# A change to a kernel

A Trainium2 kernel in Tile. Each change is traced through the code before it is run; then its result is given, and at the end why.

## The inputs

From the reference program:

~~~python
D_MODEL = 1024
BATCH = 1
SEQ = 512
DEPTH = 2
N_EVEN = (DEPTH + 1) // 2
N_ODD = DEPTH // 2
D_A = D_MODEL // 2
D_B = D_MODEL // 2
CONV_A = 31
CONV_B = 3
D_IN_EVEN = 2 * D_A + 3 * D_B
D_RNN = D_MODEL
RNN_BLOCK = 256
RNN_HEADS = D_RNN // RNN_BLOCK
CONV_C = 4
LRU_C = 8.0
N_EXPERTS = 16
N_EXPERT_GROUPS = 4
EXPERTS_PER_GROUP = N_EXPERTS // N_EXPERT_GROUPS
TOP_K = 2
D_EXPERT = D_MODEL
MOE_BLOCK = 128
LN_EPS = 1e-5
ALPHA = (2.0 * DEPTH) ** 0.25
BETA = (8.0 * DEPTH) ** -0.25
kernel_name = "hybrid_conformer_shortconv_rglru_grouped_moe_deepnorm"
_drawn_inputs = setup_inputs
def setup_inputs(seed: int = 0) -> dict:
    key = jax.random.key(seed)
    ks = jax.random.split(key, 26)
    nrm = lambda k, shape, s: jax.random.normal(k, shape, jnp.float32) * s
    a0 = jax.random.uniform(ks[19], (N_ODD, D_RNN), jnp.float32, 0.9, 0.999)
    s0 = a0 ** (1.0 / LRU_C)
    lam = jnp.log(s0) - jnp.log1p(-s0)
    return {
        "x": nrm(ks[0], (BATCH, SEQ, D_MODEL), 1.0),
        "ln1_g": 1.0 + nrm(ks[1], (DEPTH, D_MODEL), 0.02),
        "ln1_b": nrm(ks[2], (DEPTH, D_MODEL), 0.02),
        "ln2_g": 1.0 + nrm(ks[3], (DEPTH, D_MODEL), 0.02),
        "ln2_b": nrm(ks[4], (DEPTH, D_MODEL), 0.02),
        "even_w_in": nrm(ks[5], (N_EVEN, D_MODEL, D_IN_EVEN), D_MODEL ** -0.5),
        "even_a_dw": nrm(ks[6], (N_EVEN, CONV_A, D_A), CONV_A ** -0.5),
        "even_a_dw_b": nrm(ks[7], (N_EVEN, D_A), 0.02),
        "even_a_ln_g": 1.0 + nrm(ks[8], (N_EVEN, D_A), 0.02),
        "even_a_ln_b": nrm(ks[9], (N_EVEN, D_A), 0.02),
        "even_b_dw": nrm(ks[10], (N_EVEN, CONV_B, D_B), CONV_B ** -0.5),
        "even_w_out": nrm(ks[11], (N_EVEN, D_A + D_B, D_MODEL), BETA * (D_A + D_B) ** -0.5),
        "odd_w_in": nrm(ks[12], (N_ODD, D_MODEL, 2 * D_RNN), D_MODEL ** -0.5),
        "odd_c_dw": nrm(ks[13], (N_ODD, CONV_C, D_RNN), CONV_C ** -0.5),
        "odd_c_dw_b": nrm(ks[14], (N_ODD, D_RNN), 0.02),
        "odd_w_gate_a": nrm(ks[15], (N_ODD, RNN_HEADS, RNN_BLOCK, RNN_BLOCK), RNN_BLOCK ** -0.5),
        "odd_b_gate_a": nrm(ks[16], (N_ODD, RNN_HEADS, RNN_BLOCK), 0.02),
        "odd_w_gate_x": nrm(ks[17], (N_ODD, RNN_HEADS, RNN_BLOCK, RNN_BLOCK), RNN_BLOCK ** -0.5),
        "odd_b_gate_x": nrm(ks[18], (N_ODD, RNN_HEADS, RNN_BLOCK), 0.02),
        "odd_lam": lam,
        "odd_w_out": nrm(ks[20], (N_ODD, D_RNN, D_MODEL), BETA * D_RNN ** -0.5),
        "w_router": nrm(ks[21], (D_MODEL, N_EXPERTS), D_MODEL ** -0.5),
        "b_router": nrm(ks[22], (N_EXPERTS,), 0.01),
        "moe_w1": nrm(ks[23], (DEPTH, N_EXPERTS, D_MODEL, D_EXPERT), D_MODEL ** -0.5),
        "moe_w3": nrm(ks[24], (DEPTH, N_EXPERTS, D_MODEL, D_EXPERT), D_MODEL ** -0.5),
        "moe_w2": nrm(ks[25], (DEPTH, N_EXPERTS, D_EXPERT, D_MODEL), BETA * D_EXPERT ** -0.5),
    }
def setup_inputs(seed=0):
    import zlib
    import numpy as np
    out = dict(_drawn_inputs(seed))
    spreads = {}
    factors = {'even_a_ln_g': 3.03, 'even_a_ln_b': 4.335, 'odd_b_gate_a': 32.962, 'odd_b_gate_x': 8.0}
    for name, (base, spread) in spreads.items():
        noise = np.random.default_rng([zlib.crc32(name.encode()), seed]).standard_normal(out[name].shape)
        drawn = base * np.exp(spread * noise) if base else spread * noise
        out[name] = __import__('jax').numpy.asarray(drawn.astype(out[name].dtype))
    for name, factor in factors.items():
        out[name] = (out[name] * factor).astype(out[name].dtype)
    return out
~~~

## The kernel

This version passes the check below. Parts that the changes do not touch are left out, as marked.

~~~python
import math
from collections import deque
from contextlib import ExitStack
import concourse.bass as bass
import concourse.tile as tile
from concourse import mybir
from concourse.bass import ds
from concourse.masks import make_identity
from concourse._compat import with_exitstack
F32 = mybir.dt.float32
F32R = mybir.dt.float32r
BF = mybir.dt.bfloat16
I32 = mybir.dt.int32
AF = mybir.ActivationFunctionType
OP = mybir.AluOpType
AX = mybir.AxisListType
P = 128
T = 512
NT = T // P
D = 1024
KD = D // P
HALF = 512
E = 16
NG = 4
EPG = E // NG
# ... lines 26 to 33 stand in the diff
    def __init__(self, k, cap):
        self.k, self.cap = k, cap
        self.queue, self.live, self.ready = deque(), deque(), deque()
        self.lead = 0
        self.lo = k.nc.vector
    def plan(self, n, src):
        self.queue.append((n, src))
    def plan_cols(self, w, c):
        self.plan(KD, pt(w)[:, :, c * P:(c + 1) * P])
    def plan_rows(self, w, k):
        self.plan(1, pt(w)[:, k:k + 1])
    def plan_expert(self, w1, w3, w2):
        for h in range(2):
            for k in range(0, KD, 2):
                for w in (w1, w3):
                    self.plan(2, pt(w)[:, k:k + 2, h * HALF:(h + 1) * HALF])
        for k in range(KD):
            self.plan_rows(w2, k)
    def pump(self, cap=None):
        while self.queue and len(self.live) < (self.cap if cap is None else cap):
            n, src = self.queue.popleft()
            raw = self.k.V([P, n, D // n], F32, "raw")
            self.k.nc.sync.dma_start(raw, src)
            self.live.append((n, raw))
    def split(self):
# ... lines 59 to 61 left out
        wh = self.k.V([P, n, D // n], F32R, "wh")
        wl = self.k.V([P, n, D // n], F32R, "wl")
        self.k.nc.scalar.activation(wh, raw, AF.Copy)
        self.lo.tensor_tensor(wl, raw, wh.bitcast(F32), op=OP.subtract)
        self.pump()
        return wh, wl
    def get(self):
        w = self.ready.popleft() if self.ready else self.split()
        while len(self.ready) < self.lead and (self.live or self.queue):
            self.ready.append(self.split())
        return w
class Trunk:
    def __init__(self, ctx, tc, I, out, dbg=None):
        self.tc, self.nc, self.I, self.out = tc, tc.nc, I, out
        self.dbg = dbg or {}
        self.cp = ctx.enter_context(tc.tile_pool(name="consts", bufs=1))
        self.vp = ctx.enter_context(tc.tile_pool(name="vp", bufs=NV))
# ... lines 79 to 83 left out
        self.ws = Stream(self, 4)
# ... lines 85 to 87 left out
    def take(self, pool, shape, dt, s, tag):
# ... lines 89 to 91 left out
        if key not in self.kept:
            self.kept[key] = pool.tile(list(shape), dt, name=self.nm(s), tag=tag)
        return self.kept[key]
    def V(self, shape, dt=F32, s="v"):
        return self.take(self.vp, shape, dt, s, "v")
    def W(self, shape, dt=F32, s="w"):
        return self.take(self.wp, shape, dt, s, "w")
    def bank(self, shape=(P, HALF), s="b"):
        return self.take(self.pp, shape, F32, s, "b")
    def C(self, shape, dt=F32, s="c"):
        n = self.nm(s)
        return self.cp.tile(shape, dt, name=n, tag=n)
    def S(self, shape, dt=F32, s="s", bufs=3):
        return self.sp.tile(shape, dt, name=self.nm(s), tag=s, bufs=bufs)
    def hilo(self, hi, lo, src):
        self.nc.scalar.activation(hi, src, AF.Copy)
        self.nc.vector.tensor_tensor(lo, src, hi.bitcast(F32), op=OP.subtract)
    def consts(self):
# ... lines 110 to 115 stand in the diff
        nc.gpsimd.affine_select(out=self.tri, in_=self.ones, pattern=[[1, P]], compare_op=OP.is_gt,
                                fill=0.0, base=0, channel_multiplier=-1)
        it = self.C([P, P], F32)
        nc.gpsimd.iota(it, pattern=[[1, P]], base=0, channel_multiplier=0,
                       allow_small_or_imprecise_dtypes=True)
        self.iota = self.C([P, P], BF)
        nc.vector.tensor_copy(self.iota, it)
        ip = self.C([P, 1], F32)
        nc.gpsimd.iota(ip, pattern=[[0, 1]], base=0, channel_multiplier=1,
                       allow_small_or_imprecise_dtypes=True)
        self.dum = self.C([P, 2], F32)
        nc.vector.tensor_scalar(self.dum[:, 0:1], ip, float(T), None, op0=OP.add)
        nc.vector.tensor_scalar(self.dum[:, 1:2], self.dum[:, 0:1], -1.0, None, op0=OP.mult)
        self.desc = self.C([P, E], F32)
        nc.vector.tensor_scalar(self.desc, it[:, 0:E], -1.0, float(E), op0=OP.mult, op1=OP.add)
        self.aux = self.C([P, NT, E, 6], BF)
        for t in range(NT):
            nc.gpsimd.memset(self.aux[:, t, :, 0:1], float(t))
        nc.vector.tensor_copy(self.aux[:, :, :, 1:2].rearrange("p t e o -> p (t e o)"),
                              ip[:, 0:1].broadcast_to([P, NT * E]))
        nc.gpsimd.memset(self.aux[:, :, :, 2:3], 1.0)
        self.mhalf = self.C([P, 8], F32)
        nc.vector.memset(self.mhalf, -0.5)
        self.wr = self.C([P, KD, E], F32)
        nc.gpsimd.dma_start(self.wr, pt(self.I["w_router"]))
# ... lines 141 to 155 stand in the diff
            for c in range(4):
                nc.tensor.transpose(ps[:, c], src[:, (c0 + c) * P:(c0 + c + 1) * P], self.ident)
            nc.vector.tensor_copy(res[:, c0:c0 + 4, :], ps[:, :, 0:n])
        return res
    def bcast_rows(self, vec, s):
# ... lines 161 to 193 stand in the diff
        return res
    def mm3(self, ps, pairs):
        nc = self.nc
        n = len(pairs)
        for i, ((ah, al), (bh, bl)) in enumerate(pairs):
            nc.tensor.matmul(ps, ah, bh, start=(i == 0), stop=False)
            nc.tensor.matmul(ps, ah, bl, start=False, stop=False)
        for i, ((ah, al), (bh, bl)) in enumerate(pairs):
            nc.tensor.matmul(ps, al, bh, start=False, stop=(i == n - 1))
    def project_in(self, xT, w):
        wh, wl = w
        ps = self.bank()
        self.mm3(ps, [((wh[:, k], wl[:, k]), xT[k]) for k in range(KD)])
# ... lines 207 to 219 stand in the diff
                for h in range(2):
                    nc.tensor.matmul(self.po[t][h], a, w[:, 0, h * HALF:(h + 1) * HALF],
                                     start=(first and i == 0 and a is mh and w is wh),
                                     stop=(last and i == len(ks) - 1 and w is wl))
    def out_finish(self, t, x, g, b):
        nc = self.nc
        z = self.V([P, D], F32, "z")
        for h, ps in enumerate(self.po.pop(t)):
            sl = slice(h * HALF, (h + 1) * HALF)
            nc.vector.scalar_tensor_tensor(z[:, sl], x[:, sl], ALPHA, ps, op0=OP.mult, op1=OP.add)
        self.layer_norm(z, z, g, b)
        return z
    def plan_even(self):
        self.order0 = []
        for i in range(4):
# ... lines 235 to 249 stand in the diff
            acc = self.bank(s="cv")
            nc.vector.tensor_scalar(acc, av, prm[:, i, W_A + 30:W_A + 31], prm[:, i, B_A:B_A + 1],
                                    op0=OP.mult, op1=OP.add)
            yield
            for s in range(1, 31):
                nc.vector.scalar_tensor_tensor(acc[:, s:], av[:, 0:T - s], prm[:, i, 30 - s:31 - s],
                                               acc[:, s:], op0=OP.mult, op1=OP.add)
                yield
            sb = self.W([P, T], F32, "cacc")
            nc.scalar.activation(sb, acc, AF.Copy)
            self.conv[i] = sb
        def conv_g(i, av):
            acc = self.W([P, T], F32, "cacc")
            nc.scalar.activation(acc, av, AF.Identity, bias=prm[:, i, B_A:B_A + 1],
                                 scale=prm[:, i, W_A + 30:W_A + 31])
            self.conv[i] = acc
            for s in range(1, 31):
                tmp = self.W([P, T], F32, "ctmp")
                nc.scalar.activation(tmp[:, 0:T - s], av[:, 0:T - s], AF.Copy, scale=prm[:, i, 30 - s:31 - s])
                nc.gpsimd.tensor_tensor(acc[:, s:], acc[:, s:], tmp[:, 0:T - s], op=OP.add)
                yield
        def taps(n):
            while n > 0 and (active or todo):
                while todo and len(active) < 2:
                    active.append(todo.popleft())
                g = active.pop(0)
                try:
                    next(g)
                    active.append(g)
                    n -= 1
                except StopIteration:
                    pass
# ... lines 282 to 288 stand in the diff
                i = c - 4
                av = self.W([P, T], F32, "av")
                nc.scalar.activation(av, ps, AF.Sigmoid)
                nc.vector.tensor_tensor(av, av, pend.pop("val"), op=OP.mult)
                if i == 0:
                    side = conv_g(i, av)
                else:
                    todo.append(conv_v(i, av))
            elif c >= 16:
                i = c - 16
                cx = pend.pop("c")
                nc.vector.tensor_tensor(cx, cx, ps, op=OP.mult)
                y = self.W([P, T], F32, "by")
                nc.vector.tensor_scalar(y, cx, prm[:, i, W_B + 2:W_B + 3], None, op0=OP.mult)
                for s in (1, 2):
                    nc.vector.scalar_tensor_tensor(y[:, s:], cx[:, 0:T - s], prm[:, i, W_B + 2 - s:W_B + 3 - s],
# ... lines 305 to 309 left out
            else:
                i = c - 8
                y = pend.pop("y")
                nc.vector.tensor_tensor(y, y, ps, op=OP.mult)
                m = self.V([P, 2, T], F32R, "mixb")
                self.hilo(m[:, 0], m[:, 1], y)
                self.mixb[4 + i] = m
            taps(6)
            for _ in range(2):
                if side is not None and next(side, 0) == 0:
                    side = None
        while side is not None:
            if next(side, 0) == 0:
                side = None
        taps(10 ** 6)
    def even_out(self, prm, x_src, g, b):
        nc = self.nc
        G_A, BE_A = 32, 33
        nt, am = {}, {}
        def norm(t):
# ... lines 330 to 336 stand in the diff
            ps = self.bank([P, 4, P])
            for i in range(4):
                nc.tensor.transpose(ps[:, i], nt[t][:, i * P:(i + 1) * P], self.ident)
            sl = self.W([P, 4, P], F32, "sl")
            for i in range(4):
                nc.scalar.activation(sl[:, i], ps[:, i], AF.Silu,
                                     bias=prm[:, i, BE_A:BE_A + 1], scale=prm[:, i, G_A:G_A + 1])
            am[t] = self.V([P, 2, 4, P], F32R, "mixa")
            self.hilo(am[t][:, 0], am[t][:, 1], sl)
        def mix(k, t):
            if k < 4:
# ... lines 348 to 376 stand in the diff
        for c in (8, 9):
            ws.plan_cols(w_in, c)
        for hp in range(2):
            for w in (I["odd_w_gate_a"], I["odd_w_gate_x"]):
                ws.plan(4, w[0][2 * hp:2 * hp + 2].rearrange("h (k p) n -> p (h k) n", p=P))
            for c in ((10, 11, 12) if hp == 0 else (13, 14, 15)):
                ws.plan_cols(w_in, c)
        for c in range(8):
            ws.plan_cols(w_in, c)
        for k in self.korder(1):
            ws.plan_rows(I["odd_w_out"][0], k)
    def lru_scale(self, lam):
        nc, n = self.nc, KD
        t = self.C([P, 8, n])
# ... lines 391 to 395 left out
        nc.vector.reciprocal(t[:, 4], t[:, 4])
# ... lines 397 to 399 left out
        for c in range(17, 0, -2):
            nc.vector.tensor_tensor(t[:, 6], t[:, 6], t[:, 5], op=OP.mult)
            nc.vector.tensor_scalar(t[:, 6], t[:, 6], 1.0 / c, None, op0=OP.add)
        nc.vector.tensor_tensor(t[:, 6], t[:, 6], t[:, 4], op=OP.mult)
        nc.vector.tensor_scalar(t[:, 7], t[:, 0], 0.0, LRU_C / 2, op0=OP.max, op1=OP.mult)
# ... lines 405 to 489 stand in the diff
        self.acc = self.tc.dram_tile([T + P, D], F32, name=self.nm("acc"))
# ... lines 491 to 497 stand in the diff
        for h in range(2):
            ps = self.bank()
            for i in range(4):
# ... lines 501 to 507 stand in the diff
        for k in range(KD):
            nc.tensor.matmul(self.lg[:, t], xT[:, k], self.wr[:, k], start=(k == 0), stop=(k == KD - 1))
        ax = self.V([P, D], F32, "ax")
        nc.scalar.activation(ax, x1, AF.Copy, scale=ALPHA)
        nc.gpsimd.dma_start(self.acc[t * P:(t + 1) * P], ax)
    def route(self):
        nc, v = self.nc, self.nc.vector
        G4 = NT * NG
        def s(n, w=None, dt=F32):
            nm = self.nm("rt")
            return self.sp.tile([P, NT, n] if w is None else [P, n, w], dt, name=nm, tag=f"rt{n}_{w}_{dt}",
                                bufs={E: 8, 1: 8}.get(n if w is None else 0, 3))
        def b(ap, n):
            return ap.broadcast_to([P, ap.shape[1], n])
# ... lines 522 to 535 left out
        v.tensor_tensor(L, L, b(m, E), op=OP.subtract)
        th = s(E)
        nc.scalar.activation(th, L, AF.Tanh, scale=0.5)
# ... lines 539 to 546 left out
        v.tensor_tensor(pb, pb, b(sm, E), op=OP.mult)
# ... lines 548 to 554 left out
        _, sel = first_max(gs, NG)
# ... lines 556 to 566 left out
        A = s(E)
        v.tensor_tensor(A, a1, a2, op=OP.add)
        ab = s(E, None, BF)
        v.tensor_copy(ab, A)
        ps = self.bank([P, 2, NT, E], "ps")
# ... lines 572 to 584 left out
        v.tensor_tensor(a1, a1, b(m1, E), op=OP.mult)
        v.tensor_tensor(a2, a2, b(m2, E), op=OP.mult)
# ... lines 587 to 593 left out
    def extra_blocks(self):
        nc, v = self.nc, self.nc.vector
        cnt = self.S([P, 4, E], F32, "cnt", bufs=2)
# ... lines 597 to 602 left out
        ni = self.S([P, 1], I32, "ni", bufs=2)
# ... lines 604 to 606 left out
    def slots(self, cols):
        nc, v = self.nc, self.nc.vector
        n = len(cols)
        ps = self.bank([P, n, 6], "sl")
        for i, (pos, aux) in enumerate(cols):
            S = self.W([P, NT, P], BF, "S")
            for t in range(NT):
# ... lines 614 to 620 stand in the diff
        v.scalar_tensor_tensor(sc[:, 0:n, 0:1], sx[:, 0:n, 0:1], float(P), sx[:, 0:n, 1:2], op0=OP.mult, op1=OP.add)
# ... lines 622 to 630 stand in the diff
            out=xe, out_offset=None, in_=self.x1d[:, :],
            in_offset=bass.IndirectOffsetOnAxis(ap=slot[0], axis=0))
        return xe
    def expert_in(self, xe):
        nc = self.nc
        th = self.V([P, KD, P], F32R, "xeh")
        tl = self.V([P, KD, P], F32R, "xel")
        for h in range(2):
            ps = self.bank([P, 4, P])
            for i in range(4):
                k = 4 * h + i
                nc.tensor.transpose(ps[:, i], xe[:, k * P:(k + 1) * P], self.ident)
            self.hilo(th[:, 4 * h:4 * h + 4], tl[:, 4 * h:4 * h + 4], ps)
        return th, tl
    def mm_unit(self, pss, stat, w, first, last):
        nc = self.nc
        wh, wl = w
# ... lines 648 to 654 left out
    def expert(self, xeT, get, hook):
        nc = self.nc
        th, tl = xeT
        xs = [(th[:, k], tl[:, k]) for k in range(KD)]
# ... lines 659 to 672 left out
        for u in range(24):
# ... lines 674 to 681 left out
            else:
                if u == 16:
                    ys = [self.bank(s="y0"), self.bank(s="y1")]
# ... lines 685 to 691 left out
    def scatter(self, ys, slot):
        nc = self.nc
        y = self.V([P, D], F32, "y")
        for h in range(2):
            nc.scalar.activation(y[:, h * HALF:(h + 1) * HALF], ys[h], AF.Identity, scale=slot[2])
        nc.gpsimd.indirect_dma_start(
            out=self.acc[:, :], out_offset=bass.IndirectOffsetOnAxis(ap=slot[1], axis=0),
            in_=y, in_offset=None, compute_op=OP.add)
    def moe(self, layer):
        nc, tc = self.nc, self.tc
        slots, nxt = {}, {}
        def fill(es):
            for e, s in zip(es, self.slots([(self.pos[:, :, e], lambda t, e=e: self.aux[:, t, e])
                                            for e in es])):
                slots[e] = s
        fill([0])
        nxt["xe"] = self.gather(slots[0])
        fill([1, 2, 3])
        nxt[0] = self.expert_in(nxt.pop("xe"))
        self.extra_blocks()
        self.ws.cap = 24
        for e in range(E):
            if e == E - 1:
                with tc.If(self.nextra > 0):
                    it = self.S([P, 1], F32, "it", bufs=1)
                    nc.vector.memset(it, 0.0)
                    self.kept = {}
                    with tc.For_i(0, self.nextra, 1):
                        self.extra(layer, it)
                    self.kept = None
            def hook(u):
                if u == 0 and e + 1 < E:
                    nxt["xe"] = self.gather(slots[e + 1])
                if u == 4 and e % 4 == 1 and e + 3 < E:
                    fill(list(range(e + 3, e + 7)))
                if u == 13 and e + 1 < E:
# ... lines 728 to 737 stand in the diff
        g = self.S([P, 4], F32, "xg", bufs=1)
        v.tensor_scalar(f[:, 0], self.cum, it, None, op0=OP.is_le)
        v.tensor_reduce(g[:, 0:1], f[:, 0], axis=AX.X, op=OP.add)
        v.tensor_tensor(f[:, 0], f[:, 0], self.cum, op=OP.mult)
        v.tensor_reduce(g[:, 1:2], f[:, 0], axis=AX.X, op=OP.max)
        v.tensor_tensor(g[:, 2:3], g[:, 1:2], it, op=OP.subtract)
        v.tensor_scalar(g[:, 2:3], g[:, 2:3], float(P), -float(P + 1), op0=OP.mult, op1=OP.add)
        v.tensor_scalar(it, it, 1.0, None, op0=OP.add)
        ei = self.S([P, 1], I32, "xei", bufs=1)
# ... lines 747 to 749 left out
        v.tensor_scalar(f[:, 1], self.desc, g[:, 3:4], None, op0=OP.is_equal)
        t = self.S([P, NT, E], F32, "xp", bufs=1)
        v.scalar_tensor_tensor(t, self.pos, 1.0, f[:, 1:2].broadcast_to([P, NT, E]), op0=OP.add, op1=OP.mult)
        pos = self.S([P, NT], F32, "xpos", bufs=1)
# ... lines 754 to 762 left out
        slot, = self.slots([(pos, lambda t: a6[:, t])])
        xe = self.gather(slot)
        st = Stream(self, 1)
        st.lead = 0
# ... lines 767 to 769 left out
    def auxT(self):
        t = self.W([P, NT, 6, E], F32, "xat")
        for i in range(NT):
# ... lines 773 to 775 left out
def build(ctx, tc, I, out, dbg=None, stop=None):
    k = Trunk(ctx, tc, I, out, dbg)
    nc = tc.nc
    ctx.enter_context(tc.manual_schedule())
    ws = k.ws
    xt = []
    for t in range(NT):
        x = k.V([P, D], F32, "x")
        nc.sync.dma_start(x, I["x"][0][t * P:(t + 1) * P])
        xt.append(x)
    k.plan_even()
    for layer in range(2):
        for e in range(E):
            ws.plan_expert(I["moe_w1"][layer][e], I["moe_w3"][layer][e], I["moe_w2"][layer][e])
# ... lines 790 to 852 stand in the diff
        'moe_w1', 'moe_w3', 'moe_w2']
_OUT = ((1, 512, 1024), 'float32')
def kernel(**inputs):
    import numpy as _np
    import concourse.bacc as _bacc
# ... lines 858 to 862 left out
    for name in _INS:
        a = _np.ascontiguousarray(inputs[name])
        arrays[f"in_{name}_dram"] = a
        aps[name] = nc.dram_tensor(f"in_{name}_dram", a.shape, _mybir.dt.from_np(a.dtype), kind="ExternalInput").ap()
    shape, dtype = _OUT
    out = nc.dram_tensor("out_0_dram", shape, _mybir.dt.from_np(_np.dtype(dtype)), kind="ExternalOutput").ap()
# ... lines 869 to 872 left out
~~~

## The check

Each version is built for the chip and then run in the instruction-level simulator with its race detector on. The run must end, and the outputs must be finite and agree with the reference within bounds. A version can fail by a data race, a semaphore race, a deadlock, NaN or inf, wrong values, a read of memory that it has not written, or a refusal by the build. The simulator fills memory that was never written with NaN and refuses most reads of bytes that still belong to an earlier tile. Tile gives a tile its slot at its first write; tiles of one tag take their slots in the order in which the code first writes them, while other ready work may be reordered; a deadlock over slots is found when the kernel is built.

## Change 1, to the kernel above

~~~diff
--- before.py
+++ after.py
@@ -26,8 +26,8 @@
 EPS = 1e-5
 ALPHA = 4.0 ** 0.25
 LRU_C = 8.0
-NV = 42
-NW = 12
+NV = 39
+NW = 18
 def pt(ap, p=P):
     return ap.rearrange("(k p) n -> p k n", p=p)
 class Stream:
@@ -110,6 +110,8 @@
         nc = self.nc
         self.ident = self.C([P, P])
         make_identity(nc, self.ident)
+        self.identr = self.C([P, P], F32R)
+        nc.vector.tensor_copy(self.identr, self.ident)
         self.ones = self.C([P, P], BF)
         nc.vector.memset(self.ones, 1.0)
         self.tri = self.C([P, P], BF)
@@ -141,15 +143,16 @@
         self.br = self.C([P, E], F32)
         br = self.I["b_router"]
         nc.gpsimd.dma_start(self.br, bass.AP(tensor=br.tensor, offset=br.offset, ap=[[0, P], [1, E]]))
-    def channel_params(self, rows, width):
-        nc = self.nc
-        n = sum(r.shape[0] for r in rows)
+    def param_rows(self, rows, width, q):
         src = self.V([P, 1024], F32, "prow")
-        nc.gpsimd.memset(src, 0.0)
+        self.nc.vector.memset(src[:, 0:width], 0.0)
         o = 0
         for r in rows:
-            nc.gpsimd.dma_start(src[o:o + r.shape[0], 0:width], r)
+            q.dma_start(src[o:o + r.shape[0], 0:width], r)
             o += r.shape[0]
+        return src, width, o
+    def channel_params(self, src, width, n):
+        nc = self.nc
         res = self.C([P, width // P, n])
         for c0 in range(0, width // P, 4):
             ps = self.bank([P, 4, P], "pp")
@@ -161,33 +164,33 @@
         t = self.V([P, D], F32, s)
         self.nc.gpsimd.dma_start(t, bass.AP(tensor=vec.tensor, offset=vec.offset, ap=[[0, P], [1, D]]))
         return t
-    def stats(self, src, width):
+    def stats(self, parts):
         nc = self.nc
         st = self.S([P, 2, 6], F32, "bst")
-        n = width // HALF
-        for h in range(n):
-            nc.vector.bn_stats(st[:, h], src[:, h * HALF:(h + 1) * HALF])
-        mv = self.S([P, 4], F32, "mv")
-        nc.vector.bn_aggr(mv[:, 0:2], st[:, 0:n])
+        for h, q in enumerate(parts):
+            nc.vector.bn_stats(st[:, h], q)
+        mv = self.S([P, 5], F32, "mv", bufs=4)
+        nc.vector.bn_aggr(mv[:, 0:2], st[:, 0:len(parts)])
         nc.vector.tensor_scalar(mv[:, 2:3], mv[:, 1:2], EPS, None, op0=OP.add)
         nc.gpsimd.tensor_tensor(mv[:, 3:4], mv[:, 2:3], self.mhalf[:, 0:1], op=OP.pow)
         return mv
+    def halves(self, z):
+        return [z[:, h * HALF:(h + 1) * HALF] for h in range(2)]
     def layer_norm(self, o, z, g, b):
         nc = self.nc
-        mv = self.stats(z, D)
+        mv = self.stats(self.halves(z))
         nc.vector.scalar_tensor_tensor(o, z, mv[:, 0:1], g, op0=OP.subtract, op1=OP.mult)
         nc.vector.scalar_tensor_tensor(o, o, mv[:, 3:4], b, op0=OP.mult, op1=OP.add)
-    def transpose_in(self, xt, gb=None):
-        nc = self.nc
+    def turn_in(self, pss, x, t):
+        for k in range(KD):
+            self.nc.tensor.transpose(pss[k][:, t * P:(t + 1) * P], x[:, k * P:(k + 1) * P], self.ident)
+    def split_in(self, pss, gb=None):
         res = []
-        for k in range(KD):
+        for k, ps in enumerate(pss):
             th = self.V([P, 2, T], F32R, "xT")
-            ps = self.bank()
-            for t in range(NT):
-                nc.tensor.transpose(ps[:, t * P:(t + 1) * P], xt[t][:, k * P:(k + 1) * P], self.ident)
             if gb is not None:
                 v = self.W([P, T], F32, "xv")
-                nc.scalar.activation(v, ps, AF.Identity, bias=gb[:, k, 1:2], scale=gb[:, k, 0:1])
+                self.nc.scalar.activation(v, ps, AF.Identity, bias=gb[:, k, 1:2], scale=gb[:, k, 0:1])
                 ps = v
             self.hilo(th[:, 0], th[:, 1], ps)
             res.append((th[:, 0], th[:, 1]))
@@ -207,13 +210,16 @@
         return ps
     def out_begin(self, korder):
         self.wo, self.wo_left, self.po = {}, list(korder), {}
+    def out_weights(self, n):
+        for _ in range(min(n, len(self.wo_left))):
+            self.wo[self.wo_left.pop(0)] = self.ws.get()
     def out_part(self, t, ks, mix, first, last):
         nc = self.nc
         if first:
             self.po[t] = [self.bank(), self.bank()]
         for i, k in enumerate(ks):
             while k not in self.wo:
-                self.wo[self.wo_left.pop(0)] = self.ws.get()
+                self.out_weights(1)
             mh, ml = mix(k, t)
             wh, wl = self.wo[k]
             for a, w in ((mh, wh), (ml, wh), (mh, wl)):
@@ -235,15 +241,18 @@
             self.order0 += [i, 4 + i]
         for i in range(4):
             self.order0 += [12 + i, 16 + i, 8 + i]
-        for c in self.order0:
+        ks = self.korder(0)
+        for idx, c in enumerate(self.order0):
             self.ws.plan_cols(self.I["even_w_in"][0], c)
-        for k in self.korder(0):
-            self.ws.plan_rows(self.I["even_w_out"][0], k)
+            if idx >= 16:
+                for _ in range(2):
+                    self.ws.plan_rows(self.I["even_w_out"][0], ks.pop(0))
     def korder(self, layer):
         return list(range(KD)) if layer else [4, 5, 6, 7, 0, 1, 2, 3]
     def conv_mixer(self, xT, prm):
-        nc = self.nc
+        nc, ws = self.nc, self.ws
         W_A, B_A, W_B = 0, 31, 34
+        self.out_begin(self.korder(0))
         self.mixb, self.conv = {}, {}
         todo, active = deque(), []
         def conv_v(i, av):
@@ -282,7 +291,12 @@
         side = None
         pend = {}
         for idx, c in enumerate(self.order0):
-            ps = self.project_in(xT, self.ws.get())
+            ws.lo = nc.vector if idx < 3 else nc.gpsimd
+            if idx == 14:
+                ws.cap = 6
+            ps = self.project_in(xT, ws.get())
+            if idx >= 16:
+                self.out_weights(2)
             if c < 4:
                 pend["val"] = ps
             elif c < 8:
@@ -330,7 +344,7 @@
             ps = self.bank()
             for i in range(4):
                 nc.tensor.transpose(ps[:, i * P:(i + 1) * P], self.conv[i][:, t * P:(t + 1) * P], self.ident)
-            mv = self.stats(ps, HALF)
+            mv = self.stats([ps])
             nt[t] = self.W([P, HALF], F32, "nt")
             nc.vector.tensor_scalar(nt[t], ps, mv[:, 0:1], mv[:, 3:4], op0=OP.subtract, op1=OP.mult)
         def back(t):
@@ -348,29 +362,33 @@
                 return am[t][:, 0, k], am[t][:, 1, k]
             return tuple(self.mixb[k][:, j, t * P:(t + 1) * P] for j in range(2))
         A, B = [0, 1, 2, 3], [4, 5, 6, 7]
-        self.out_begin(self.korder(0))
+        x1 = {}
+        def finish(t):
+            x1[t] = self.out_finish(t, x_src(t), g, b)
+        self.out_part(0, B, mix, True, False)
+        self.out_part(1, B, mix, True, False)
         norm(0)
         norm(1)
-        self.out_part(0, B, mix, True, False)
+        self.out_part(2, B, mix, True, False)
         back(0)
         norm(2)
-        self.out_part(1, B, mix, True, False)
         back(1)
         norm(3)
+        self.out_part(0, A, mix, False, True)
         back(2)
-        self.out_part(0, A, mix, False, True)
-        x0 = self.out_finish(0, x_src(0), g, b)
+        finish(0)
         back(3)
         self.out_part(1, A, mix, False, True)
-        x1 = self.out_finish(1, x_src(1), g, b)
-        self.router_tile(0, x0)
-        self.out_part(2, B + A, mix, True, True)
-        x2 = self.out_finish(2, x_src(2), g, b)
-        self.router_tile(1, x1)
-        self.out_part(3, B + A, mix, True, True)
-        x3 = self.out_finish(3, x_src(3), g, b)
-        self.router_tile(2, x2)
-        self.router_tile(3, x3)
+        finish(1)
+        self.out_part(2, A, mix, False, True)
+        self.router_tile(0, x1.pop(0))
+        finish(2)
+        self.out_part(3, B, mix, True, False)
+        self.router_tile(1, x1.pop(1))
+        self.out_part(3, A, mix, False, True)
+        self.router_tile(2, x1.pop(2))
+        finish(3)
+        self.router_tile(3, x1.pop(3), True)
     def plan_odd(self):
         I, ws = self.I, self.ws
         w_in = I["odd_w_in"][0]
@@ -405,85 +423,101 @@
         nc.vector.scalar_tensor_tensor(t[:, 7], t[:, 6], LRU_C, t[:, 7], op0=OP.mult, op1=OP.add)
         return t[:, 7]
     def rglru_mixer(self, xT, prm, lsc):
-        nc = self.nc
+        nc, ws, v = self.nc, self.ws, self.nc.vector
         W_C, B_C, B_GA, B_GX = 0, 4, 5, 6
         hs, self.mixo = {}, {}
         xc, xch = {}, {}
         wg = {}
-        def gate_weights(hp):
-            wg[hp] = (self.ws.get(), self.ws.get())
+        work = deque()
+        def recurrence(h, tp, sq, t1):
+            hv = self.V([P, 2, T], F32, "hv")
+            for i in range(2):
+                aa = self.W([P, T], F32, "aa")
+                v.tensor_scalar(tp[i], tp[i], 1.0, None, op0=OP.add)
+                v.reciprocal(tp[i], tp[i])
+                yield 3.7
+                v.tensor_scalar(aa, tp[i], 2.0, -1.0, op0=OP.mult, op1=OP.add)
+                v.tensor_tensor(tp[i], tp[i], sq[i], op=OP.mult)
+                v.tensor_tensor(t1[i], t1[i], tp[i], op=OP.mult)
+                yield 1.6
+                v.tensor_tensor_scan(hv[:, i], aa, t1[i], 0.0, op0=OP.mult, op1=OP.add)
+                hs[2 * h + i] = hv[:, i]
+                yield 1.1
+        def spend(budget, until=None):
+            while work and (until not in hs if until is not None else budget > 0):
+                c = next(work[0], None)
+                if c is None:
+                    work.popleft()
+                else:
+                    budget -= c
         def gates(h):
-            js = (2 * h, 2 * h + 1)
-            tp, t1 = {}, {}
-            for j in js:
-                for w, dst, bias in ((wg[h // 2][0], tp, B_GA), (wg[h // 2][1], t1, B_GX)):
+            tp, sq, t1 = [], [], []
+            for i in range(2):
+                j = 2 * h + i
+                got = []
+                for w, bias in ((wg[h // 2][0], B_GA), (wg[h // 2][1], B_GX)):
                     wh, wl = w
-                    c0, k0 = (j % 2) * P, 2 * (h % 2)
+                    c0, k0 = i * P, 2 * (h % 2)
                     ps = self.bank()
-                    self.mm3(ps, [((wh[:, k0 + i, c0:c0 + P], wl[:, k0 + i, c0:c0 + P]), xch[2 * h + i])
-                                  for i in range(2)])
+                    self.mm3(ps, [((wh[:, k0 + q, c0:c0 + P], wl[:, k0 + q, c0:c0 + P]), xch[2 * h + q])
+                                  for q in range(2)])
                     s = self.W([P, T], F32, "gt")
                     nc.scalar.activation(s, ps, AF.Sigmoid, bias=prm[:, j, bias:bias + 1])
-                    dst[j] = s
-                nc.scalar.activation(tp[j], tp[j], AF.Tanh, scale=lsc[:, j:j + 1])
-                nc.gpsimd.tensor_tensor(t1[j], t1[j], xc.pop(j), op=OP.mult)
-            rr, aa = {}, {}
-            for j in js:
-                rr[j] = self.W([P, T], F32, "rr")
-                nc.vector.tensor_scalar(rr[j], tp[j], 1.0, None, op0=OP.add)
-                nc.vector.reciprocal(rr[j], rr[j])
-                aa[j] = self.W([P, T], F32, "aa")
-                nc.vector.tensor_scalar(aa[j], rr[j], 2.0, -1.0, op0=OP.mult, op1=OP.add)
-            for j in js:
-                nc.scalar.activation(tp[j], tp[j], AF.Sqrt, scale=4.0)
-            hv = self.V([P, 2, T], F32, "hv")
-            for j in js:
-                nc.vector.tensor_tensor(rr[j], rr[j], tp[j], op=OP.mult)
-                nc.vector.tensor_tensor(t1[j], t1[j], rr[j], op=OP.mult)
-                nc.vector.tensor_tensor_scan(hv[:, j % 2], aa[j], t1[j], 0.0, op0=OP.mult, op1=OP.add)
-                hs[j] = hv[:, j % 2]
+                    got.append(s)
+                nc.scalar.activation(got[0], got[0], AF.Tanh, scale=lsc[:, j:j + 1])
+                nc.gpsimd.tensor_tensor(got[1], got[1], xc.pop(j), op=OP.mult)
+                tp.append(got[0])
+                t1.append(got[1])
+            for i in range(2):
+                s = self.W([P, T], F32, "sq")
+                nc.scalar.activation(s, tp[i], AF.Sqrt, scale=4.0)
+                sq.append(s)
+            work.append(recurrence(h, tp, sq, t1))
         for idx, c in enumerate(list(range(8, 16)) + list(range(8))):
-            if c == 10:
-                gate_weights(0)
-            if c == 13:
-                gate_weights(1)
-            ps = self.project_in(xT, self.ws.get())
+            if c in (10, 13):
+                wg[len(wg)] = (ws.get(), ws.get())
+            ps = self.project_in(xT, ws.get())
             if c >= 8:
                 j = c - 8
-                v = self.W([P, T], F32, "xc")
-                nc.vector.tensor_scalar(v, ps, prm[:, j, W_C + 3:W_C + 4], prm[:, j, B_C:B_C + 1],
-                                        op0=OP.mult, op1=OP.add)
+                x = self.W([P, T], F32, "xc")
+                v.tensor_scalar(x, ps, prm[:, j, W_C + 3:W_C + 4], prm[:, j, B_C:B_C + 1],
+                                op0=OP.mult, op1=OP.add)
                 for s in range(1, 4):
-                    nc.vector.scalar_tensor_tensor(v[:, s:], ps[:, 0:T - s], prm[:, j, W_C + 3 - s:W_C + 4 - s],
-                                                   v[:, s:], op0=OP.mult, op1=OP.add)
-                xc[j] = v
+                    v.scalar_tensor_tensor(x[:, s:], ps[:, 0:T - s], prm[:, j, W_C + 3 - s:W_C + 4 - s],
+                                           x[:, s:], op0=OP.mult, op1=OP.add)
+                xc[j] = x
                 m = self.V([P, 2, T], F32R, "xch")
-                self.hilo(m[:, 0], m[:, 1], v)
+                self.hilo(m[:, 0], m[:, 1], x)
                 xch[j] = (m[:, 0], m[:, 1])
-                if j >= 2 and j % 2 == 0:
+                spend(4.0)
+                if j >= 3 and j % 2 == 1:
                     gates(j // 2 - 1)
             else:
                 if c == 0:
                     gates(3)
-                    self.ws.cap = 14
+                    wg.clear()
+                    ws.cap = 3
+                    self.out_begin(self.korder(1))
                 y = self.W([P, T], F32, "gy")
                 nc.scalar.activation(y, ps, AF.Gelu_apprx_tanh)
-                nc.vector.tensor_tensor(y, y, hs[c], op=OP.mult)
+                spend(0, until=c)
+                v.tensor_tensor(y, y, hs[c], op=OP.mult)
                 m = self.V([P, 2, T], F32R, "mixo")
                 self.hilo(m[:, 0], m[:, 1], y)
                 self.mixo[c] = m
+                spend(3.0)
     def odd_out(self, x_src, g, b):
         def mix(k, t):
             return tuple(self.mixo[k][:, j, t * P:(t + 1) * P] for j in range(2))
         ks = self.korder(1)
-        self.out_begin(ks)
         x1 = {}
         for t in range(NT):
-            self.out_part(t, ks, mix, True, True)
-            x1[t] = self.out_finish(t, x_src(t), g, b)
+            self.out_part(t, ks[:6], mix, True, False)
             if t:
                 self.router_tile(t - 1, x1.pop(t - 1))
-        self.router_tile(NT - 1, x1.pop(NT - 1))
+            self.out_part(t, ks[6:], mix, False, True)
+            x1[t] = self.out_finish(t, x_src(t), g, b)
+        self.router_tile(NT - 1, x1.pop(NT - 1), True)
     def router_begin(self):
         self.lg = self.bank([P, NT, E], "lg")
         self.x1d = self.tc.dram_tile([T, D], F32, name=self.nm("x1d"))
@@ -491,7 +525,7 @@
         z = self.V([P, D], F32, "zero")
         self.nc.gpsimd.memset(z, 0.0)
         self.nc.gpsimd.dma_start(self.acc[T:T + P], z)
-    def router_tile(self, t, x1):
+    def router_tile(self, t, x1, last=False):
         nc = self.nc
         nc.gpsimd.dma_start(self.x1d[t * P:(t + 1) * P], x1)
         xT = self.V([P, KD, P], F32, "x1T")
@@ -501,7 +535,7 @@
                 k = 4 * h + i
                 nc.tensor.transpose(ps[:, i * P:(i + 1) * P], x1[:, k * P:(k + 1) * P], self.ident)
             o = xT[:, 4 * h:4 * h + 4].rearrange("p k n -> p (k n)")
-            if h:
+            if h and last:
                 nc.vector.tensor_copy(o, ps)
             else:
                 nc.scalar.activation(o, ps, AF.Copy)
@@ -614,7 +648,7 @@
                 v.tensor_scalar(S[:, t], self.iota, pos[:, t:t + 1], None, op0=OP.is_equal)
             for t in range(NT):
                 nc.tensor.matmul(ps[:, i], S[:, t], aux(t), start=(t == 0), stop=(t == NT - 1))
-        sc = self.S([P, 4, 8], F32, "sc", bufs=8)
+        sc = self.S([P, 4, 3], F32, "sc", bufs=8)
         sx = self.S([P, 4, 6], F32, "sx")
         ii = self.S([P, 2, 4], I32, "ii", bufs=8)
         v.tensor_copy(sx[:, 0:n], ps)
@@ -622,9 +656,10 @@
         v.scalar_tensor_tensor(sc[:, 0:n, 0:1], sx[:, 0:n, 2:3], self.dum[:, 1:2], sc[:, 0:n, 0:1],
                                op0=OP.mult, op1=OP.add)
         v.tensor_scalar(ii[:, 0, 0:n], sc[:, 0:n, 0], self.dum[:, 0:1], float(T - 1), op0=OP.add, op1=OP.min)
-        v.tensor_scalar(ii[:, 1, 0:n], sc[:, 0:n, 0], self.dum[:, 0:1], None, op0=OP.add)
+        v.tensor_scalar(sc[:, 0:n, 2], sc[:, 0:n, 0], self.dum[:, 0:1], None, op0=OP.add)
+        v.tensor_copy(ii[:, 1, 0:n], sc[:, 0:n, 2])
         v.tensor_reduce(sc[:, 0:n, 1], sx[:, 0:n, 3:6], axis=AX.X, op=OP.add)
-        return [(ii[:, 0, i:i + 1], ii[:, 1, i:i + 1], sc[:, i, 1:2]) for i in range(n)]
+        return [(ii[:, 0, i:i + 1], ii[:, 1, i:i + 1], sc[:, i, 1:2], sc[:, i, 2:3]) for i in range(n)]
     def gather(self, slot):
         xe = self.V([P, D], F32, "xe")
         self.nc.gpsimd.indirect_dma_start(
@@ -728,10 +763,56 @@
                     nxt[e + 1] = self.expert_in(nxt.pop("xe"))
                 if e == E - 2 and u == 0:
                     self.ws.cap = 8
-                if e == E - 1 and u == 20:
-                    self.ws.lead = 0
+                if e == E - 1:
+                    if u == 2:
+                        self.base_begin(slots[e][3])
+                    if 10 <= u < 14:
+                        self.base_split(u - 10)
+                    if u == 20:
+                        self.ws.lead = 0
             ys = self.expert(nxt.pop(e), self.ws.get, hook)
-            self.scatter(ys, slots.pop(e))
+            if e < E - 1:
+                self.scatter(ys, slots.pop(e))
+        yh = self.V([P, 2, HALF], F32R, "yh")
+        yl = self.V([P, 2, HALF], F32R, "yl")
+        gate = slots[E - 1][2]
+        for t in range(NT - 1):
+            self.base_mm(t)
+        for h in range(2):
+            nc.scalar.activation(yh[:, h], ys[h], AF.Copy, scale=gate)
+            nc.vector.scalar_tensor_tensor(yl[:, h], ys[h], gate, yh[:, h].bitcast(F32),
+                                           op0=OP.mult, op1=OP.subtract)
+        self.yhl = (yh, yl)
+    def base_begin(self, tok):
+        nc = self.nc
+        self.bz, self.bs, self.bp = [], {}, {}
+        for t in range(NT):
+            z = self.V([P, D], F32, "az")
+            nc.gpsimd.dma_start(z, self.acc[t * P:(t + 1) * P])
+            self.bz.append(z)
+        it = self.W([P, T], F32, "it")
+        nc.gpsimd.iota(it, pattern=[[1, T]], base=0, channel_multiplier=0, allow_small_or_imprecise_dtypes=True)
+        self.place = self.W([P, T], F32R, "place")
+        nc.vector.tensor_scalar(self.place, it, tok, None, op0=OP.is_equal)
+    def base_split(self, t):
+        z = self.bz[t]
+        h, l = self.V([P, D], F32R, "azh"), self.V([P, D], F32R, "azl")
+        self.hilo(h, l, z)
+        self.bs[t] = (h, l)
+        self.bz[t] = None
+    def base_mm(self, t):
+        self.bp[t] = [self.bank(), self.bank()]
+        for h, ps in enumerate(self.bp[t]):
+            for i, q in enumerate(self.bs[t]):
+                self.nc.tensor.matmul(ps, self.identr, q[:, h * HALF:(h + 1) * HALF], start=(i == 0), stop=False)
+    def total(self, t):
+        if t not in self.bp:
+            self.base_mm(t)
+        pss = self.bp.pop(t)
+        for h, ps in enumerate(pss):
+            for i, q in enumerate(self.yhl):
+                self.nc.tensor.matmul(ps, self.place[:, t * P:(t + 1) * P], q[:, h], start=False, stop=(i == 1))
+        return pss
     def extra(self, layer, it):
         nc, v, I = self.nc, self.nc.vector, self.I
         f = self.S([P, 4, E], F32, "xf", bufs=1)
@@ -790,63 +871,85 @@
         if layer == 0:
             k.plan_odd()
     ws.pump(4)
+    rows0 = k.param_rows([I["even_a_dw"][0], I["even_a_dw_b"], I["even_a_ln_g"], I["even_a_ln_b"],
+                          I["even_b_dw"][0]], 512, nc.scalar)
     k.consts()
-    prm = k.channel_params([I["even_a_dw"][0], I["even_a_dw_b"], I["even_a_ln_g"], I["even_a_ln_b"],
-                            I["even_b_dw"][0]], 512)
-    ws.cap, ws.lead, ws.lo = 16, 2, nc.gpsimd
-    xT = k.transpose_in(xt)
+    pss = [k.bank() for _ in range(KD)]
+    for t in range(NT):
+        k.turn_in(pss, xt[t], t)
     xt = None
-    prm1 = k.channel_params([I["odd_c_dw"][0], I["odd_c_dw_b"], I["odd_b_gate_a"].rearrange("o h n -> o (h n)"),
-                             I["odd_b_gate_x"].rearrange("o h n -> o (h n)"), I["odd_lam"],
-                             I["ln2_g"][0:1], I["ln2_b"][0:1]], 1024)
+    xT = k.split_in(pss)
+    prm = k.channel_params(*rows0)
+    rows1 = k.param_rows([I["odd_c_dw"][0], I["odd_c_dw_b"], I["odd_b_gate_a"].rearrange("o h n -> o (h n)"),
+                          I["odd_b_gate_x"].rearrange("o h n -> o (h n)"), I["odd_lam"],
+                          I["ln2_g"][0:1], I["ln2_b"][0:1]], 1024, nc.gpsimd)
+    g1 = k.bcast_rows(I["ln1_g"][0], "g1")
+    b1 = k.bcast_rows(I["ln1_b"][0], "b1")
+    k.router_begin()
+    ws.cap, ws.lead = 14, 2
+    k.conv_mixer(xT, prm)
+    xT = None
+    ws.lo = nc.vector
+    prm1 = k.channel_params(*rows1)
     lsc = k.lru_scale(prm1[:, :, 7])
-    for layer in range(2):
-        if layer == 0:
-            k.conv_mixer(xT, prm)
-            def x_src(t):
-                x = k.V([P, D], F32, "xr")
-                nc.scalar.dma_start(x, I["x"][0][t * P:(t + 1) * P])
-                return x
-        else:
-            k.rglru_mixer(xT, prm1, lsc)
-            def x_src(t):
-                x = k.V([P, D], F32, "xr")
-                nc.scalar.dma_start(x, x2d[t * P:(t + 1) * P])
-                return x
-        xT = None
-        ws.cap = 8
-        g1 = k.bcast_rows(I["ln1_g"][layer], "g1")
-        b1 = k.bcast_rows(I["ln1_b"][layer], "b1")
-        k.router_begin()
-        if layer == 0:
-            k.even_out(prm, x_src, g1, b1)
-        else:
-            k.odd_out(x_src, g1, b1)
-        g1 = b1 = None
-        ws.cap, ws.lo = 26, nc.vector
-        ws.pump()
-        k.route()
-        k.moe(layer)
-        g2 = k.bcast_rows(I["ln2_g"][layer], "g2")
-        b2 = k.bcast_rows(I["ln2_b"][layer], "b2")
-        xs = []
-        if layer == 0:
-            x2d = tc.dram_tile([T, D], F32, name="x2d")
-        for t in range(NT):
-            z = k.V([P, D], F32, "z2")
-            nc.sync.dma_start(z, k.acc[t * P:(t + 1) * P])
-            xs.append(z)
-        for t in range(NT):
-            z = xs[t]
-            k.layer_norm(z, z, g2, b2)
-            if layer == 0:
-                nc.gpsimd.dma_start(x2d[t * P:(t + 1) * P], z)
-            else:
-                nc.scalar.dma_start(out[0][t * P:(t + 1) * P], z)
-        if layer == 0:
-            ws.lead = 2
-            xT = k.transpose_in(xs)
-            xs = None
+    def x_src(t):
+        x = k.V([P, D], F32, "xr")
+        nc.scalar.dma_start(x, I["x"][0][t * P:(t + 1) * P])
+        return x
+    k.even_out(prm, x_src, g1, b1)
+    g1 = b1 = None
+    ws.cap = 24
+    ws.pump()
+    k.route()
+    k.moe(0)
+    x2d = tc.dram_tile([T, D], F32, name="x2d")
+    ns = []
+    for t in range(NT):
+        pss = k.total(t)
+        mv = k.stats(pss)
+        nc.vector.scalar_tensor_tensor(mv[:, 4:5], mv[:, 0:1], -1.0, mv[:, 3:4], op0=OP.mult, op1=OP.mult)
+        n = k.V([P, D], F32, "n2")
+        for q, ps in zip(k.halves(n), pss):
+            nc.scalar.activation(q, ps, AF.Identity, bias=mv[:, 4:5], scale=mv[:, 3:4])
+        ns.append(n)
+    pss = [k.bank() for _ in range(KD)]
+    for t in range(NT):
+        k.turn_in(pss, ns[t], t)
+        nc.gpsimd.dma_start(x2d[t * P:(t + 1) * P], ns[t])
+    ns = None
+    ws.lead = 2
+    xT = k.split_in(pss, prm1[:, :, 8:10])
+    g2 = k.bcast_rows(I["ln2_g"][0], "g2")
+    b2 = k.bcast_rows(I["ln2_b"][0], "b2")
+    g1 = k.bcast_rows(I["ln1_g"][1], "g1")
+    b1 = k.bcast_rows(I["ln1_b"][1], "b1")
+    k.router_begin()
+    ws.lo, ws.cap = nc.gpsimd, 5
+    k.rglru_mixer(xT, prm1, lsc)
+    xT = None
+    ws.lo = nc.vector
+    def x_src(t):
+        x = k.V([P, D], F32, "xr")
+        nc.scalar.dma_start(x, x2d[t * P:(t + 1) * P])
+        nc.gpsimd.tensor_tensor(x, x, g2, op=OP.mult)
+        nc.gpsimd.tensor_tensor(x, x, b2, op=OP.add)
+        return x
+    k.odd_out(x_src, g1, b1)
+    g1 = b1 = g2 = b2 = None
+    ws.cap = 24
+    ws.pump()
+    k.route()
+    k.moe(1)
+    g2 = k.bcast_rows(I["ln2_g"][1], "g2")
+    b2 = k.bcast_rows(I["ln2_b"][1], "b2")
+    for t in range(NT):
+        pss = k.total(t)
+        mv = k.stats(pss)
+        z = k.V([P, D], F32, "z2")
+        for h, q in enumerate(k.halves(z)):
+            nc.vector.scalar_tensor_tensor(q, pss[h], mv[:, 0:1], k.halves(g2)[h], op0=OP.subtract, op1=OP.mult)
+        nc.vector.scalar_tensor_tensor(z, z, mv[:, 3:4], b2, op0=OP.mult, op1=OP.add)
+        nc.sync.dma_start(out[0][t * P:(t + 1) * P], z)
 _INS = ['x', 'ln1_g', 'ln1_b', 'ln2_g', 'ln2_b', 'even_w_in', 'even_a_dw', 'even_a_dw_b', 'even_a_ln_g',
         'even_a_ln_b', 'even_b_dw', 'even_w_out', 'odd_w_in', 'odd_c_dw', 'odd_c_dw_b', 'odd_w_gate_a',
         'odd_b_gate_a', 'odd_w_gate_x', 'odd_b_gate_x', 'odd_lam', 'odd_w_out', 'w_router', 'b_router',
~~~

### Trace

1. Hunks in order.
 - NV 42→39, NW 12→18.
 - New constant `identr`.
 - `channel_params` is split into `param_rows` plus transposes.
 - `stats` takes a list of parts; `mv` is [P,5], bufs=4.
 - `transpose_in` becomes `turn_in`/`split_in` over 8 banks.
 - `out_weights` is new; even rows are interleaved with columns in the plan.
 - `conv_mixer` prefetches output weights.
 - `even_out` is reordered.
 - The RG-LRU recurrence becomes generators.
 - `odd_out` is split 6+2; `router_tile` gets `last`.
 - `sc` is 4×3 with a float token column.
 - Expert 15 is added through PE (`base_*`, `total`) rather than by scatter.
 - `build` is unrolled per layer.

2. Space. At 4 KiB per V tile and 2 KiB per W tile, 42·4+12·2 = 192 KiB and 39·4+18·2 = 192 KiB. `identr` adds 512 B. `sc` drops from 128 B to 48 B, or 64 B if rounded to 32, over 8 slots: 512 to 640 B saved. `mv` goes from 3 to 4 slots, 32 B. The net is between −96 and +32 B. The total cannot be formed, as pool lines are left out; growth is negligible.

3. Parameter rows. `memset(src[:, 0:width], 0.0)` clears half the tile for width 512. Is the other half read? `src[:, (c0 + c) * P:...]` with c0=0 and c up to 3 stops at column 512. The rows are 31+1+1+1+3=37, and W_B=34 and G_A=32 fit. For layer 1, rows 8 and 9 are ln2_g and ln2_b, as `prm1[:, :, 8:10]` needs, and `prm1` is made before that use.

4. Stream order. `plan_even` puts two output rows after each of the columns at idx 16..19 of `order0`. `conv_mixer` does `ws.get()` for the column, then `out_weights(2)`: 4·2=8 rows in `korder(0)`. `min(n, len(self.wo_left))` bounds it. Planned and taken order agree. In the odd layer, columns 8,9, then gate pairs before c=10 and c=13, match `if c in (10, 13)`; the right side is evaluated before `len(wg)`, giving keys 0 and 1.

5. V slots at the tightest conv point, idx 19 of `order0`. xT 8, column pair 2, six output rows 12, two ready pairs 4, raws 6 (cap 6 from idx 14: 14 falls to 6 by the end of idx 17), prow/g1/b1 3, mixb 3: 38 of 39. The next `out_weights(2)` needs two more pairs. Do these block? The idx 19 projection is already issued and frees xT and its column, 10 tiles, without a later tile.

6. V slots in `even_out`: rows 16, mixb 4, g1/b1 2, raws 6, ready 4 make 32. `finish(1)` adds am[2], am[3], z0, xr and z1: 37. `odd_out`: mixo 8, four broadcasts, rows 16, ready 4, raws 3 make 35; `router_tile` adds z, x1T and ax: 38. In the rglru loop at c=13: xT 8, broadcasts 4, both gate sets 8, raws 5, ready 4, column 2, xch 4, hv 1: 36.

7. V slots in `moe` with cap 24: raws 24, current pair 2, ready 4, xeT 2, xe 1, next pair 2 make 35, plus hidden tiles of `expert` whose lines are left out. If those are a hi/lo pair the sum is 37. At expert 15 the cap is 8, so az 4 and azh/azl 8 fit easily.

8. PSUM. `pss = [k.bank() for _ in range(KD)]` needs 8 banks, which is all of PSUM. A slot is given at first write, so `lg` from the early `router_begin` takes none until `router_tile`. In `even_out`, po for tiles 0, 1, 2 hold 6 and two rotate for norm/back; `finish(0)` frees two before `lg` is written. In `moe`, `base_mm(0..2)` hold 6 and ys 2: exactly 8. `base_mm(3)` in `total(3)` follows release of ys and of bp[0]. The pool's bufs line is left out.

9. W slots in rglru. `spend(4.0)` at j=4..7 leaves, at c=0, h1's second half (3) and h2 (6). With xc 6,7 this is 11. `gates(3)` takes it to 14, then 13 as xc frees, then 15 with sq; gy 16, aa 17. That is within 18; the old 12 would not hold it.

10. Recurrence values. `sq` reads tp in `gates`, before the generator's `tensor_scalar(tp[i], tp[i], 1.0...)`; Tile records that write after read. Then tp=1/(1+t), aa=2tp−1, t1·=tp·sqrt(4t), as before. Is hs[c] there when read? `spend(0, until=c)` runs generators until c is in `hs`; `gates(3)` at c=0 supplies h=3. Gates h=0,1,2 run at j=3,5,7, after xch[2h+1] and their weight set exist.

11. Expert 15. `tok` is `sc[:, i, 2:3]`, the token number; an empty slot gives T+p ≥ 512, never equal to iota 0..511, so its row of `place` is zero. `place[:, t*P:...]` is the stationary operand [slots, tokens] and `q[:, h]` is [slots, 512], so `lhsT.T @ rhs` scatters the rows to tokens. The identity matmul opens each bank with start, and `total` continues with start=False. The Trainium skill's PSUM page says another start in the same bank and quadrant would clear those bits; each half owns its bank, so none does. yh+yl equals gate·y.

12. Is anything missing from `acc` when `base_begin` reads at u=2? Scatters of experts 0..14 and the extra loop precede it in program order on the same DRAM tile, and Tile orders the read behind them. The DMA skill page warns that the queue alone would not. No scatter to that `acc` follows, since `if e < E - 1` skips it.

13. Operands. GpSimd work (`iota`, x·g2, x+b2, pow) is all on SBUF. `yl` has one PSUM input. `identr`, `place`, azh and azl are written as F32R. In `total`, `bn_stats` reads a 512-wide bank into st[:, h].

14. Layer norms. Layer 0: bias mv[4]=−mean·rstd, scale rstd; `split_in` applies gain and bias, and `x_src` reapplies g2 and b2 to the stored n. Layer 1: (ps−mean)·g, then ·rstd+b. Both agree with the old formula.

15. Weighing. No certain fault appears. The riskiest new access is the expert 15 path into `acc` and `total`, closed by `if e < E - 1` with Tile's ordering. The residual risk is a slot deadlock from 39 V tiles under cap 24, or eight PSUM banks, where deciding lines are left out. The forecast is a pass.

Verdict before the run: it passes the check (chance of passing: 77 in 100).

### Result

The version passed the check.

## Why change 1 passed

A near version deadlocked:

~~~text
DeadlockException: Deadlock detected!
Tile wl2074_8949 (needed by I-8951, InstTensorTensor from kernel.py::65) is waiting for a slot of tag 'v' of pool 'vp' (bufs=39); all of that tag's slots are held by b11879_7974, b21877_7970, g11878_7972, g21876_7968, mixo1998_8560, mixo2009_8611, mixo2016_8655, mixo2024_8700, mixo2031_8744, mixo2037_8785, mixo2043_8822, mixo2049_8859, raw2046_8829, raw2054_8868, raw2057_8880, raw2060_8892, raw2063_8904, raw2066_8916, raw2069_8928, raw2072_8940, wh2038_8788, wh2044_8825, wh2052_8864, wh2055_8876, wh2058_8888, wh2061_8900, wh2064_8912, wh2067_8924, wh2070_8936, wh2073_8948, wl2039_8789, wl2045_ [cut]
[cut]
~~~

From that version to this one:

~~~diff
--- before.py
+++ after.py
@@ -497,5 +497,5 @@
                     gates(3)
                     wg.clear()
-                    ws.cap = 8
+                    ws.cap = 3
                     self.out_begin(self.korder(1))
                 y = self.W([P, T], F32, "gy")
~~~

It holds because the weight stream leaves room in the 39 `v` slots while `odd_out` loads its rows. At c=0 the passing version sets `ws.cap = 3`. In `odd_out`, g1, b1, g2 and b2 hold 4 slots and the eight mixo tiles hold 8. None of these frees before tile 0 has consumed all eight output rows, and later tiles still need the rows. Eight hi/lo pairs are 16 more, 28 in all. `get` with lead 2 adds up to two ready pairs (4) and at most 3 raws, making 35; `xr`, z, x1T and ax then fit, 38 or 39 in the worst overlap.

The near version has `ws.cap = 8`. Its message lists the same 4 broadcasts and 8 mixo tiles, then 8 raws and ten wh tiles. These are 30 holders, and two wl names follow before the cut; with 39 in total, seven more are hidden, which are likely wl tiles too. The tenth, `wl2074_8949`, finds no slot. All eight rows plus two lead pairs need 20 slots, and 4+8+8+20 = 40 exceeds 39. The oldest raw is the source of this pair and is freed only after the blocked subtraction; the other seven belong to queued later weights, which are split only after this pair, so nothing releases. The rule comes from the code and the message.

On a chip. No chip run of this version is shown, and a pass in the simulator leaves that open.

The trace in hindsight. The forecast was right. Step 6 decided it: it counts `odd_out` as "mixo 8, four broadcasts, rows 16, ready 4, raws 3 make 35", which is correct and is exactly where cap 8 gives 40. Its 38 adds z, x1T and ax; the next tile's `xr` can make 39, still within the pool. Step 15's doubt of "a slot deadlock from 39 V tiles under cap 24" is settled: the build completed. Steps 7 and 8 rested partly on left-out lines, the `expert` body and the PSUM pool's bufs. Step 13 misplaces one call: `bn_stats` runs in `stats`, on the banks that `total` returns, not in `total`;

To carry over. When a prefetch cap shares a pool tag with long-lived tiles, add held tiles, all consumer rows, lead pairs and the cap at the tightest phase, and compare with bufs.
